# A change to a kernel

A Trainium2 kernel in raw Bass. Each change is traced through the code before it is run; then its result is given, and at the end why.

## The inputs

From the reference program:

~~~python
D_MODEL = 1024
BATCH = 1
SEQ = 256
DEPTH = 2
GRID_W = 64
CTX_LEN = 256
N_MIXERS = 4
Q_BLOCK = 128
ROPE_THETA = 10000.0
NORM_EPS = 1e-6
CONV_WIDTH = 31
CONV_PAD = CONV_WIDTH // 2
GQA_HEADS = 16
GQA_KV_HEADS = 4
GQA_GROUP = GQA_HEADS // GQA_KV_HEADS
GQA_HEAD_DIM = D_MODEL // GQA_HEADS
POOL_WINDOWS = (2, 4, 8, 16)
POOL_GROUP = D_MODEL // len(POOL_WINDOWS)
MLA_HEADS = 16
MLA_NOPE = 64
MLA_ROPE = 32
MLA_V = 64
MLA_QK = MLA_NOPE + MLA_ROPE
MLA_Q_LORA = 768
MLA_KV_LORA = 256
D_FF = 4 * D_MODEL
N_CONV = (DEPTH + 3) // N_MIXERS
N_GQA = (DEPTH + 2) // N_MIXERS
N_POOL = (DEPTH + 1) // N_MIXERS
N_MLA = DEPTH // N_MIXERS
MEM_LEN = 256
EPS = 1e-6
N_NORMS = 8
D_FF_2 = 2816
RW_HEADS = 8
RW_HEAD_DIM = 64
RW_WIDTH = RW_HEADS * RW_HEAD_DIM
RW_DECAY_RANK = 64
RW_AAA_RANK = 64
RW_GATE_RANK = 128
RW_LN_EPS = 64e-5
RW_SIZES = (RW_WIDTH, RW_WIDTH, RW_WIDTH, RW_DECAY_RANK, RW_AAA_RANK, RW_GATE_RANK)
RT_HEADS = 4
RT_KEY_DIM = 128
RT_VAL_DIM = 128
def setup_inputs(seed=0):
    out = dict(first_inputs(seed))
    for name, value in second_inputs(seed + 1).items():
        if name != "x":
            out[name + "_2"] = value
    return out
def setup_inputs(seed=0):
    import zlib
    import numpy as np
    out = dict(_drawn_inputs(seed))
    spreads = {}
    factors = {'conv_b_dw': 3.282,
     'conv_ln_b': 5.32,
     'gqa_q_norm': 8.0,
     'gqa_k_norm': 8.0,
     'rw_ln_g_2': 4.845,
     'rw_ln_b_2': 4.373,
     'rt_gn_g_2': 3.887,
     'rt_gn_b_2': 3.958,
     'dsa_q_norm_g_2': 6.167,
     'dsa_kv_norm_g_2': 8.0,
     'sc_conv_b_2': 48.675}
    for name, (base, spread) in spreads.items():
        noise = np.random.default_rng([zlib.crc32(name.encode()), seed]).standard_normal(out[name].shape)
        drawn = base * np.exp(spread * noise) if base else spread * noise
        out[name] = __import__('jax').numpy.asarray(drawn.astype(out[name].dtype))
    for name, factor in factors.items():
        out[name] = (out[name] * factor).astype(out[name].dtype)
    return out
~~~

## The kernel

This version passes the check below. Parts that the changes do not touch are left out, as marked.

~~~python
from contextlib import ExitStack, contextmanager
import numpy as np
import concourse.bass as bass
from concourse import mybir
F32 = mybir.dt.float32
F32R = mybir.dt.float32r
ACT = mybir.ActivationFunctionType
ALU = mybir.AluOpType
AX = mybir.AxisListType.X
P = 128
T = 256
D = 1024
# ... lines 13 to 46 left out
CONSTS = [("ident", 128), ("ones", 128), ("eps", 4), ("blk", 128), ("gqa_rot", 128), ("rt_rot", 128), ("gqa_cos", 512),
# ... lines 48 to 56 left out
VEC_AT, VEC_N = columns(VECTORS)
CON_AT, CON_N = columns(CONSTS)
# ... lines 59 to 71 left out
def constant_arrays():
    f = np.float32
    p = np.arange(P)
    c = {"ident": np.eye(P, dtype=f), "ones": np.ones((P, P), f)}
# ... lines 76 to 90 left out
    c["gqa_cos"] = np.concatenate([np.ones((P, T), f), np.cos(ang)], 1)
# ... lines 92 to 113 left out
    return np.ascontiguousarray(np.concatenate([c[n].astype(f) for n, _ in CONSTS], 1))
# ... lines 115 to 179 left out
def vector_columns(a):
# ... lines 181 to 192 left out
    return np.ascontiguousarray(np.concatenate([v[n] for n, _ in VECTORS], 1))
# ... lines 194 to 212 left out
def build(nc, const, vec, xs, mem, weights, out, plan):
    with ExitStack() as ctx:
# ... lines 215 to 225 left out
        con = sb("con", CON_N)
# ... lines 227 to 238 left out
        ps = ctx.enter_context(nc.psum_tensor("ps", [P, 8, 512], F32))
# ... lines 240 to 245 left out
        pe_done, act_done, dve_done, pool_done = (sem(f"{k}_done") for k in ("pe", "act", "dve", "pool"))
# ... lines 247 to 252 left out
        inputs_in = [sem(f"{n}_in") for n in ("con", "vec", "x", "mem", "con_rest")]
        out_stored = sem("out_stored")
        def c(name):
            start, width = CON_AT[name]
            return con[:, start:start + width]
        def v(name, i=0, n=1):
            start, _ = VEC_AT[name]
# ... lines 260 to 277 left out
        TILE_STEPS = {1: (3, 1), 2: (5, 2)}
        ACC_FREE = {"mlp1": ("dve", "mlp1.acc_free"),
                    "f0": ("dve", "mlp1_x7"), "f1": ("dve", "x0_z7"), "f2": ("dve", "f1_z7"), "f3": ("dve", "x1_z7")}
        ident, ones, blk = c("ident"), c("ones"), c("blk")
# ... lines 282 to 325 left out
        used_up, _ = CON_AT["gqa_cos"]
        GSQ, GRR = area(9216, 2, 512), con[:, used_up:used_up + 1024].rearrange("p (q t) -> p q t", q=2)
# ... lines 328 to 370 left out
        def _(sp):
            sp.dma_start(vecs[:, :], vec).then_inc(inputs_in[1], 16)
            sp.dma_start(con[:, 0:CON_HEAD], const[:, 0:CON_HEAD]).then_inc(inputs_in[0], 16)
# ... lines 374 to 387 left out
        def _(pe):
# ... lines 389 to 411 left out
            def column_sums(bank, src, tiles, name, what=ones, wait=None):
# ... lines 413 to 417 left out
            def unread(bank, count):
                for _ in range(count):
                    pe.matmul(ps[:, bank, 0:T], ones, con[:, 0:T], start=True, stop=True, skip_group_check=True)
# ... lines 421 to 431 left out
            def first_two(dsts, starts, tag, halves=lambda half, k: HS2[:, half, k, :], sums=False):
# ... lines 433 to 439 left out
                for k in range(KT):
                    if sums and k in (0, 5):
                        pe.wait_ge(dve_done, at("dve", f"{tag}_f{k // 5}"))
                        for j in (0, 1) if k == 0 else (4, 5):
                            ins = pe.matmul(ps[:, 2, 0:T], ones, H[:, j, LAT], start=(j == 0), stop=(j == 5), skip_group_check=True)
# ... lines 445 to 527 left out
            def folded_sums(tag, t0=0):
                for k in (0, KT - 2, KT - 1):
                    pe.wait_ge(*(after("act", f"{tag}sq{k}") if k else after("dve", f"{tag}_fold")))
                    ins = pe.matmul(ps[:, 2, 0:2 * T - t0], ones, H[:, k, t0:2 * T], start=(k == 0), stop=(k == KT - 1),
# ... lines 532 to 537 left out
            for b in range(4):
                pe.wait_ge(dve_done, at("dve", f"n0_add{b}"))
                ins = pe.matmul(ps[:, 2, :], ones, H[:, 2 * b, :], start=(b == 0), stop=(b == 3))
# ... lines 541 to 551 left out
            for j in range(KT):
# ... lines 553 to 561 left out
                for q in range(2):
                    split_tile(ps[:, 2 * (j % 2) + q, :], f"pw1_{j}_{q}", True, conv_halves)
# ... lines 564 to 583 left out
            def mean_sums(n):
                for k in sums_at.get(n, ()):
                    pe.wait_ge(*after("dve" if k <= CONV_TILES else "act", f"conv{k}"))
                    ins = pe.matmul(ps[:, 3, :], ones, CV[:, k, :], start=(k == order[0]), stop=(k == order[-1]), skip_group_check=True)
# ... lines 588 to 688 left out
            for k in range(KT):
                pe.wait_ge(act_done, at("act", f"memsq{k}"))
                ins = pe.matmul(ps[:, 3, 0:T], ones, MSQ[:, k, :], start=(k == 0), stop=(k == KT - 1))
# ... lines 692 to 809 left out
            def sums_post(tag):
                for k in (6, 7, 0):
# ... lines 812 to 815 left out
                    ins = pe.matmul(ps[:, 2, 0:T], ones, HL(k), start=(k == 6), stop=(k == 0), skip_group_check=True)
# ... lines 817 to 819 left out
            def sums_pre(tag):
                pe.wait_ge(dve_done, at("dve", f"{tag}_f2"))
                for j in range(2):
                    ins = pe.matmul(ps[:, 2, 0:T], ones, HL(j), start=(j == 0), stop=(j == 1), skip_group_check=True)
# ... lines 824 to 948 left out
            group_means("rt", RO, ones, 4, lambda q: ("act", f"rt_o{2 * q + 1}"))
            recurrence_pair(5)
            pe.wait_ge(dve_done, at("dve", "rt_sin3"))
            group_squares("rt", ones, GSQ)
# ... lines 953 to 989 left out
            def key_products(t):
                for m in range(4):
# ... lines 992 to 998 left out
                    if m % 2:
                        s.step(ins.then_inc(pe_done, 1), f"rw_mm{t}_{m // 2}")
# ... lines 1001 to 1008 left out
            pe.wait_ge(dve_done, at("dve", "rw_bonus"))
            pe.wait_ge(act_done, at("act", "rw_tm7"))
            key_products(1)
            def per_unit(t, product, lhs, rhs, name):
                for h in range(8):
                    for ch in range(2):
                        ins = pe.matmul(SOLVE(t, ch, product)[:, h * 64:(h + 1) * 64], lhs(t * 8 + h)[CHUNKS[ch]], rhs(t * 8 + h)[CHUNKS[ch]],
                                        start=True, stop=True, skip_group_check=True)
                s.step(ins.then_inc(pe_done, 1), name)
            for t in range(2):
                pe.wait_ge(dve_done, at("dve", f"rw_al{t}_0"))
                per_unit(t, 0, lambda u: AL[:, 0, u, :], lambda u: EYE, f"rw_x{t}_0")
                per_unit(t, 1, lambda u: MK[:, u, 2, :], lambda u: VT[:, u // 8, (u % 8) * 64:(u % 8 + 1) * 64], f"rw_w1_{t}")
            for n in range(1, RW_LEVELS):
                for t in range(2):
                    pe.wait_ge(dve_done, at("dve", f"rw_al{t}_{n}"))
                    if n == 1:
                        pe.wait_ge(dve_done, at("dve", f"rw_ti{t}"))
                    else:
                        pe.wait_ge(act_done, at("act", f"rw_ti{t}_{n - 1}"))
                    per_unit(t, 0, lambda u: AL[:, n % 2, u, :], lambda u: TI[:, u, :], f"rw_x{t}_{n}")
                for t in range(2):
                    pe.wait_ge(act_done, at("act", f"rw_w1_{t}" if n == 1 else f"rw_tt{t}_{n - 1}"))
                    pe.wait_ge(dve_done, at("dve", f"rw_xi{t}_{n}"))
                    if n < RW_LEVELS - 1:
                        per_unit(t, 0, lambda u: TT[:, u, :], XI, f"rw_dt{t}_{n}")
                    per_unit(t, 1, XI, lambda u: TT[:, u, :], f"rw_dtt{t}_{n}")
            for t in range(2):
                pe.wait_ge(act_done, at("act", f"rw_tt{t}_{RW_LEVELS - 1}"))
                per_unit(t, 0, lambda u: TT[:, u, :], lambda u: W1[:, u // 8, (u % 8) * 64:(u % 8 + 1) * 64], f"rw_tv{t}")
                for m in range(4):
                    for ch in range(2):
                        for x in range(2):
                            h = 2 * m + x
                            ins = pe.matmul(ps[CHUNKS[x], 4 * t + 2 * ch + 1, m * 64:(m + 1) * 64], AT[CHUNKS[ch], t, h * 64:(h + 1) * 64],
                                            TT[CHUNKS[ch], t * 8 + h, :], start=True, stop=True, skip_group_check=True)
                s.step(ins.then_inc(pe_done, 1), f"rw_ta{t}")
            y_at = lambda t, x, m, a, b: ps[64 * x:64 * x + 64, 6 * t + x, m * P + a:m * P + b]
            def y_values(ch, first=False):
                t, a = ch // 2, 64 * (ch % 2)
                for m in range(4):
                    for x in range(2):
                        h = 2 * m + x
                        pe.matmul(y_at(t, x, m, a, a + 64), VT[a:a + 64, t, h * 64:(h + 1) * 64], MK[a:a + 64, t * 8 + h, 3, :],
                                  start=(first and m == 0), stop=False, skip_group_check=True)
            def y_states(ch):
                t, a = ch // 2, 64 * (ch % 2)
                for m in range(4):
                    for x in range(2):
                        rows = slice(64 * x, 64 * x + 64)
                        ins = pe.matmul(y_at(t, x, m, a, a + 64), SK[rows, ch, m, :], AR[rows, m, 1, ch * 64:(ch + 1) * 64],
                                        start=False, stop=True, skip_group_check=True)
                return ins
            def y_updates(ch):
                t, a = ch // 2, 64 * (ch % 2)
                for m in range(4):
                    for x in range(2):
                        h = 2 * m + x
                        ins = pe.matmul(y_at(t, x, m, a, a + 64), UB[a:a + 64, t, h, :], MK[a:a + 64, t * 8 + h, 1, :], start=False,
                                        stop=True, skip_group_check=True)
                return ins
            def u_products(ch):
                lo = 64 * (ch % 2)
                for h in range(8):
                    kl = lo_of(h)
                    ins = pe.matmul(ps[lo:lo + 64, 2 + h % 2, (h // 2) * 64:(h // 2 + 1) * 64],
                                    TAT[kl:kl + 64, h // 2, ch * 64:(ch + 1) * 64], SK[kl:kl + 64, ch, h // 2, :],
                                    start=True, stop=True, skip_group_check=True)
                s.step(ins.then_inc(pe_done, 1), f"rw_u{ch}")
            def s_products(ch):
                t, lo = ch // 2, 64 * (ch % 2)
                for m in range(4):
                    for first in (True, False):
                        for x in range(2):
                            h, kl = 2 * m + x, 64 * x
                            cut = slice(h * 64, (h + 1) * 64)
                            keys = (BT if first else KTM)[lo:lo + 64, t, cut]
                            vals = UB[lo:lo + 64, t, h, :] if first else VT[lo:lo + 64, t, cut]
                            ins = pe.matmul(ps[kl:kl + 64, 4 + ch % 2, m * 64:(m + 1) * 64], keys, vals, start=first,
                                            stop=not first, skip_group_check=True)
# ... lines 1089 to 1094 stand in the diff
            s_products(0)
            y_updates(0)
            pe.wait_ge(dve_done, at("dve", "rw_s1"))
            u_products(1)
            y_values(2)
            pe.wait_ge(dve_done, at("dve", "rw_u1"))
            s_products(1)
            y_values(1)
# ... lines 1103 to 1108 stand in the diff
            y_updates(2)
            pe.wait_ge(dve_done, at("dve", "rw_s3"))
            u_products(3)
            pe.wait_ge(pe_done, s.n)
            y_states(2)
            s.step(y_states(3).then_inc(pe_done, 1), "rw_states")
            pe.wait_ge(pe_done, s.n)
            pe.wait_ge(dve_done, at("dve", "rw_u3"))
            s.step(y_updates(3).then_inc(pe_done, 1), "rw_y1")
            pe.wait_ge(act_done, at("act", "rw_y1"))
            pe.wait_ge(dve_done, at("dve", "rw_u3"))
            group_means("rw", YR, blk, 0, lambda q: ("dve", "rw_y1"))
            group_squares("rw", blk, WSQ)
            m0_rows = lambda r: (r + 4) % KT
            m0_out = ("m0", KT, lambda r: Y[:, m0_rows(r), :], lambda r: ("dve", f"yb{r}" if r < 4 else f"ya{r - 4}"))
            row_products(*m0_out, 0, 4)
            row_products(*m0_out, 4, 8)
            sums_post("m0")
            xattn("x0")
            ffn("f1")
            ffn("f2")
            split_section("m1", M1_PANELS)
            pair(0, "ds_cq", "m1")
            split_tile(ps[:, 1, 0:T], "ds_ckv")
            split_tile(ps[:, 1, T:2 * T], "ds_ki", False)
            pe.wait_ge(dve_done, at("dve", "f2_z7"))
            for u in range(6):
                if u >= 2:
                    pe.wait_ge(dve_done, at("dve", f"sc_raw{u - 2}"))
                pair(4 + u % 2, f"sc_p{u}")
                if u == 0:
                    pe.wait_ge(dve_done, at("dve", "ds_ki"))
                    for x in range(2):
                        pe.matmul(ps[CHUNKS[x], 3, 0:T], EYE[0:64], KS[0:64], start=True, stop=True, skip_group_check=True)
                    for t in range(2):
                        ins = pe.matmul(ps[:, 3, T + 8 * t:T + 8 * t + 8], KS[64:72, t * P:(t + 1) * P], ident[64:72, 64:72],
                                        start=False, stop=True, skip_group_check=True)
                    s.step(ins.then_inc(pe_done, 1), "ds_kw")
            for q in range(2):
                pe.wait_ge(act_done, at("act", f"ds_sq{q}"))
                ins = pe.matmul(ps[:, 2, 0:T], ones, SQD[:, q, :], start=(q == 0), stop=(q == 1), skip_group_check=True)
            s.step(ins.then_inc(pe_done, 1), "ds_cqsum")
            pe.wait_ge(act_done, at("act", "ds_sq2"))
            pe.wait_ge(act_done, at("act", "ds_w"))
            s.step(pe.matmul(ps[:, 3, 0:T], ones, SQD[:, 2, :], start=True, stop=True).then_inc(pe_done, 1), "ds_kvsum")
            pe.wait_ge(dve_done, at("dve", "sc_raw4"))
            memory_pair("x1", 0, 4)
            for name, dst in (("ds_qi", 6), ("ds_q", 0)):
                w = panel()
                pe.wait_ge(dve_done, at("dve", "ds_cqn"))
                pe.wait_ge(dve_done, at("dve", "ds_ki"))
                for m in range(4):
                    for r in range(2):
                        ins = pe.matmul(ps[:, dst + m // 2, (m % 2) * T:(m % 2 + 1) * T],
                                        w[:, r * 512 + m * P:r * 512 + (m + 1) * P], CQ[:, r, :],
                                        start=(r == 0 and m % 2 == 0), stop=(r == 1), skip_group_check=True)
                used(ins, name)
            pe.wait_ge(act_done, at("act", "x1_kv0"))
            pe.wait_ge(dve_done, at("dve", "ds_ckvn"))
            pe.wait_ge(dve_done, at("dve", "sc_raw5"))
            for t in range(2):
                ins = pe.transpose(ps[:, 4, t * P:(t + 1) * P], CKV[:, t * P:(t + 1) * P], ident)
            s.step(ins.then_inc(pe_done, 1), "ds_ckt")
            pe.wait_ge(act_done, at("act", "ds_qi"))
            for u, (h, t) in enumerate(DSA_ORDER):
                lo = lo_of(h)
                if u >= 4:
                    pe.wait_ge(act_done, at("act", f"ds_rl{u - 4}"))
                bank = 4 + (h % 2) * 2 + t
                if u == 0:
                    pe.wait_ge(act_done, at("act", "ds_ckt"))
                s.step(pe.matmul(ps[:, bank, 0:(t + 1) * P], QI[lo:lo + 64, h // 2, t * P:(t + 1) * P],
                                 KI[lo:lo + 64, 0:(t + 1) * P], start=True, stop=True).then_inc(pe_done, 1), f"ds_l{u}")
                if u % 2 == 0:
                    continue
                if u == 1:
                    pe.wait_ge(act_done, at("act", "ds_q"))
                if u % 8 == 1:
                    w = panel()
                for k in (u % 8 - 1, u % 8):
# ... lines 1189 to 1230 left out
        def _(act):
# ... lines 1232 to 1245 left out
            def mod_norm(tag, layer, which, segs, wait, last, shift=True, square=True, before=None):
# ... lines 1247 to 1252 left out
                for k in range(KT if shift else 0):
                    for g in segs:
                        act.wait_ge(dve_done, at("dve", f"{tag}g{k}_{g}"))
# ... lines 1256 to 1344 left out
            act.dma_start(con[:, CON_HEAD:CON_N], const[:, CON_HEAD:CON_N]).then_inc(inputs_in[4], 16)
# ... lines 1346 to 1400 left out
            for k in range(KT):
                for g in range(2):
                    part = slice(g * T, (g + 1) * T)
                    act.wait_ge(dve_done, at("dve", f"n1g{k}_{g}"))
# ... lines 1405 to 1424 left out
            for k in range(KT):
                for g in range(2):
                    part = slice(g * T, (g + 1) * T)
                    act.wait_ge(dve_done, at("dve", f"n2g{k}_{g}"))
# ... lines 1429 to 1656 left out
            for n in range(1, RW_LEVELS):
                for t in range(2):
                    if n < RW_LEVELS - 1:
                        halves(0, t, f"rw_dt{t}_{n}", flat(TI, t))
                        plan["act", f"rw_ti{t}_{n}"] = s.n
                    halves(1, t, f"rw_dtt{t}_{n}", flat(TT, t))
                    plan["act", f"rw_tt{t}_{n}"] = s.n
# ... lines 1664 to 1728 left out
        def _(dve):
# ... lines 1730 to 1740 left out
            def mod_norm(tag, n, segs):
                t0 = min(segs) * T
                invert(tag, len(segs) * T)
                for k in range(KT):
                    for g in segs:
                        s.step(dve.scalar_tensor_tensor(
                            out=H[:, k, g * T:(g + 1) * T], in0=X[:, k, g * T:(g + 1) * T],
                            scalar=GS[:, n, k, g:g + 1], in1=RS[:, 0, g * T - t0:(g + 1) * T - t0],
                            op0=ALU.mult, op1=ALU.mult).then_inc(dve_done, 1), f"{tag}g{k}_{g}")
# ... lines 1750 to 1786 left out
            def hidden_dve(tag, tiles, kinds, nxt=None, held_x=None):
# ... lines 1788 to 1790 left out
                steps, _ = TILE_STEPS[kinds]
# ... lines 1792 to 1885 left out
            def convolve(count):
                first, done[0] = done[0], min(done[0] + count, len(taps))
                for tap, j in taps[first:done[0]]:
# ... lines 1889 to 1893 left out
                    else:
                        dve.wait_ge(dve_done, at("dve", f"tap{tap - 1}_{j}"))
                        ins = dve.scalar_tensor_tensor(out=cv(j), in0=src, scalar=w, in1=cv(j), op0=ALU.mult, op1=ALU.add)
                    s.step(ins.then_inc(dve_done, 1), f"tap{tap}_{j}")
# ... lines 1898 to 2335 left out
            def level(n, t):
                mask = c("rw_level")[:, n * 64:(n + 1) * 64].unsqueeze(1).to_broadcast([P, 8, 64])
                s.step(dve.tensor_tensor(AL[:, n % 2, 8 * t:8 * t + 8, :], MK[:, 8 * t:8 * t + 8, 0, :], mask, ALU.mult).then_inc(dve_done, 1),
                       f"rw_al{t}_{n}")
            for t in range(2):
                for m in range(2):
                    dve.wait_ge(pe_done, at("pe", f"rw_mm{t}_{m}"))
# ... lines 2343 to 2358 left out
            for n in range(1, RW_LEVELS):
                for t in range(2):
                    dve.wait_ge(pe_done, at("pe", f"rw_x{t}_{n}"))
                    for ch in range(2):
                        rows = CHUNKS[ch]
                        s.step(dve.tensor_tensor(H[rows, 2 * t:2 * t + 2, LAT].rearrange("p a (b t) -> p a b t", b=4),
                                                 SOLVE(t, ch, 0).rearrange("p (a b t) -> p a b t", a=2, b=4),
                                                 eye[rows].unsqueeze(1).unsqueeze(1).to_broadcast([64, 2, 4, 64]), ALU.add).then_inc(dve_done, 1),
                               f"rw_xi{t}_{n}")
# ... lines 2368 to 2488 left out
        def _(pool):
# ... lines 2490 to 2530 left out
def make(bacc, arrays):
    plan = {}
    for _ in range(2):
# ... lines 2534 to 2538 left out
def kernel(**inputs):
# ... lines 2540 to 2542 left out
    nc, _ = make(bacc, arrays)
    y = run(nc, [arrays], core_ids=[0]).results[0]["y"]
    return np.ascontiguousarray(y.transpose(2, 1, 0)).reshape(1, T, D)
~~~

## The check

Each version is built for the chip and then run in the instruction-level simulator with its race detector on. The run must end, and the outputs must be finite and agree with the reference within bounds. A version can fail by a data race, a semaphore race, a deadlock, NaN or inf, wrong values, a read of memory that it has not written, or a refusal by the build. The simulator fills memory that was never written with NaN and refuses most reads of bytes that still belong to an earlier tile.

## Change 1, to the kernel above

~~~diff
--- before.py
+++ after.py
@@ -1089,6 +1089,8 @@
                 s.step(ins.then_inc(pe_done, 1), f"rw_s{ch + 1}")
             pe.wait_ge(act_done, at("act", "rw_ta0"))
             y_values(0, True)
+            for _ in range(2):
+                pe.matmul(ps[:, 3, T:2 * T], ones, con[:, 0:T], start=True, stop=True, skip_group_check=True)
             pe.wait_ge(act_done, at("act", "rw_ta1"))
             y_values(3, True)
             pe.wait_ge(dve_done, at("dve", "rw_u0"))
@@ -1103,6 +1105,7 @@
             y_updates(1)
             pe.wait_ge(dve_done, at("dve", "rw_s2"))
             u_products(2)
+            pe.matmul(ps[:, 3, T:2 * T], ones, con[:, 0:T], start=True, stop=True, skip_group_check=True)
             pe.wait_ge(dve_done, at("dve", "rw_u2"))
             s_products(2)
             s.step(y_states(1).then_inc(pe_done, 1), "rw_y0")
~~~

### Trace

1. Hunk 1, after `y_values(0, True)`: two matmuls into `ps[:, 3, T:2 * T]` (bank 3, columns 256..511, all 128 partitions), `ones` stationary, `con[:, 0:T]` moving, start and stop set, no increment.
   Hunk 2, between `u_products(2)` and `pe.wait_ge(dve_done, at("dve", "rw_u2"))`: one matmul of the same form, no increment.

2. Are the operands legal? `con[:, 0:T]` covers "ident" (0..127) and "ones" (128..255). The `GRR` overlay starts at the column of `gqa_cos`, after ident, ones, eps, blk, gqa_rot and rt_rot, so beyond column 255. `unread` already uses the same operands and flags. The output is 256 fp32 columns, 1 KiB, inside one 2 KiB bank. Shapes give [128,128] by [128,256] into [128,256]. Nothing is refused and nothing unwritten is read.

3. Could the additions damage data or has_written bits? `u_products` writes bank `2 + h % 2` at columns `(h // 2) * 64`: h=1 gives bank 3, 0..63; h=3 gives 64..127; h=7 gives 192..255. The new columns 256..511 are disjoint from these. A start matmul clears bits over the whole bank, as the Trainium skill's PSUM page says, but every u product has `start=True, stop=True`, so no open group lives in bank 3. `y_at` uses banks `6 * t + x`: 0, 1, 6, 7. `s_products` uses 4 and 5. Those open groups keep their bits, so values survive.

4. Hunk 1: who may still read bank 3? The `rw_ta` products for t=0 write bank `4 * t + 2 * ch + 1`: 1 and 3, columns 0..255. The preceding line is `pe.wait_ge(act_done, at("act", "rw_ta0"))`, which names the evacuation of those products. The older solve output of t=0 was waited for through `rw_tt0_{RW_LEVELS - 1}`. `rw_tv0` is product 0, placed outside the banks that the ta products use. The ACT lines of `rw_ta0` are left out, but the name covers t=0, both chunks. No reader of bank 3 is visible beyond that wait, and the next writer is `u_products(1)` on the same queue. Hunk 1 holds on the printed lines.

5. Hunk 2: which event releases the readers? `u_products(2)` has lo = 0 and writes partitions 0..63 of banks 2 and 3. For h=0, 2, 4, 6 the bank is 2; for h=1, 3, 5, 7 it is 3. Its last line is `s.step(ins.then_inc(pe_done, 1), f"rw_u{ch}")`, so `pe_done` reaches `rw_u2` when the h=7 matmul completes. The next PE wait is on the DVE step `rw_u2`, after which `s_products(2)` reads `UB`. That DVE step is what turns the products in banks 2 and 3 into `UB`; its body is left out, but the h=1 product exists only in bank 3 and PE cannot read PSUM.

6. Does anything order the new matmul against that DVE read? It stands before `pe.wait_ge(dve_done, at("dve", "rw_u2"))`, and has no wait of its own. The earlier wait is `rw_s2`, which precedes the u products altogether. DVE in turn is released at `rw_u2`, an increment issued before the new matmul, and the matmul increments nothing DVE could wait on. Therefore both are free at the same moment: PE streams 256 columns into bank 3 across all four quadrants, while DVE reads bank 3 on partitions 0..63.

7. Do the disjoint columns rescue it? DVE reads 0..255, PE writes 256..511. The Trainium skill's PSUM page states that two engines on the same bank and 32-partition quadrant collide whether or not they touch the same bytes, and asks for guarding by bank and quadrant. Quadrants 0 and 1 of bank 3 are shared. The question stays open to the failure: no line closes it.

8. Does the unmodified order avoid this? After `u_products(1)` comes `y_values(2)` in banks 6 and 7 while DVE reads banks 2 and 3. After `u_products(2)` PE went straight to the wait. So the new matmul is the first write into a bank whose reader has just been released.

9. Can counts or waits shift? The additions take no `s.step`, so `pe_done` numbers stay, as do `pe.wait_ge(pe_done, s.n)` values. No semaphore race or deadlock appears.

10. Weighing: values stay right by columns, hunk 1 is guarded by `rw_ta0`, and hunk 2 has an unordered PE write to bank 3 beside the DVE read for `rw_u2`. The overlap is near certain since both start on the same completion. The forecast is a PSUM bank conflict, reported as a data race; the remaining doubt is whether the disjoint columns escape the detector.

Verdict before the run: it fails with a data race (chance of passing: 14 in 100).

### Result

The version failed with a data race.

~~~text
PsumBankConflict: PSUM bank conflict (core 0): DVE READ(ps) and the earlier PE WRITE(ps) both use PSUM bank 3, partitions 0-31, and nothing orders them: the earlier instruction is PE instruction #8046 and engine DVE is only synchronized with PE instructions through #8045.
Prior Instruction I-9214 :  PE Matmult out=[dt.float32@ps_set+1792:[[4096, 128], [1, 256]]] in=[dt.float32@con_set:[[4292, 128], [1, 256]], dt.float32@con_set+128:[[4292, 128], [1, 128]]] start_tensor_calc=True stop_tensor_calc=True tile_size=(128, 128) tile_position=(0, 0) 
Current Instruction I-18316 : DVE TensorTensor out=[dt.float32@arena_set+4672:[[22528, 64], [128, 4], [1, 64]]] in=[dt.float32@ps_set+1536:[[4096, 64], [1, 256]], dt.float32@arena_set+13376:[[22528, 64], [128, 4], [1, 64]]] op=AluOpType.add  update:S[dve_done]++1
~~~

## Trying a fix

Steps 5 to 7 found this. PE #8046, the hunk 2 matmul, starts at ps+1792 (bank 3, column 256); the DVE add for `rw_u2` reads 256 columns from ps+1536. DVE is synchronized through #8045, the last matmul of `u_products(2)`. Bank 4's reader was already awaited.

~~~diff
--- before.py
+++ after.py
@@ -1106,5 +1106,5 @@
             pe.wait_ge(dve_done, at("dve", "rw_s2"))
             u_products(2)
-            pe.matmul(ps[:, 3, T:2 * T], ones, con[:, 0:T], start=True, stop=True, skip_group_check=True)
+            pe.matmul(ps[:, 4, T:2 * T], ones, con[:, 0:T], start=True, stop=True, skip_group_check=True)
             pe.wait_ge(dve_done, at("dve", "rw_u2"))
             s_products(2)
~~~

The added matmul keeps its place but leaves bank 3 to DVE. Bank 4 was last written by `s_products(0)`; the waits for `rw_s1` and `rw_s2` precede the new write. `s_products(2)` reopens bank 4 afterwards in PE order, in columns 0 to 255. No count changes. The remaining risk is a left-out reader of bank 4, or one beside hunk 1's bank 3 matmuls; neither is likely. Chance of passing: 90 in 100.

The patched version passed the check.

The run confirms that the bank 3 conflict is gone and that both hunk 1 matmuls stand; on a chip the patched version was not run. The patch cures the fault by moving one write to bank 4. It adds no wait and keeps all three matmuls in place. That the `rw_s1` and `rw_s2` waits cover every reader of bank 4 rested on left-out lines, as did "Bank 4's reader was already awaited".

## Why change 1 failed

The rule that decides the case is in the message and in the Trainium skill's PSUM page: two engines on one bank and quadrant must be ordered, whatever the columns.

Before the change, the matmul of `u_products(2)` that raised `pe_done` was PE's last write to bank 3 before its wait for the DVE step `rw_u2`. No PE write could then meet the read.

By that page an actual overlap on a chip raises `PSUM_COLLISION` and mostly corrupts the read. How often these two would overlap is not run.

The trace in hindsight. The forecast was right, for the right cause. Steps 6 and 7 decided it. Step 6's "both are free at the same moment" and step 10's "both start on the same completion" are not shown by the printed lines: the DVE read waits for the last u product to complete, while the added matmul has no wait of its own and follows it in the PE queue. So step 10's "near certain" overlap is unsupported; the message shows only that nothing orders the two. Step 4 rested partly on left-out lines: the ACT body behind `rw_ta0` and the definition of `SOLVE`. The patched version keeps both matmuls of the first hunk and passes, which settles them for the simulator. Step 5 inferred the unprinted DVE body, and the message's read agrees with it. The doubt in step 10, whether disjoint columns escape the detector, is settled: they do not.

To carry over. When a matmul is added after the instruction whose increment releases a PSUM reader, check that it shares no bank and quadrant with the reader (another bank, or other quadrants of the same bank, is enough), or that a wait on the reader stands before it; different columns do not help.
